# A change to a kernel

A Trainium2 kernel in Tile. Each change is traced through the code before it is run; then its result is given, and at the end why.

## The inputs

From the reference program:

~~~python
D_MODEL = 1024
BATCH = 1
SEQ = 1024
DEPTH = 1
MEM_LEN = 256
N_MLSTM_HEADS = 4
MLSTM_HEAD_DIM = 128
MLSTM_WIDTH = N_MLSTM_HEADS * MLSTM_HEAD_DIM
CONV_WIDTH = 4
MLSTM_CHUNK = 128
N_DIFF_HEADS = 4
DIFF_QK_DIM = 64
DIFF_V_DIM = 2 * DIFF_QK_DIM
DIFF_WIDTH = N_DIFF_HEADS * DIFF_V_DIM
Q_BLOCK = 128
N_MEM_HEADS = 4
MEM_HEAD_DIM = 128
MEM_WIDTH = N_MEM_HEADS * MEM_HEAD_DIM
MIX_WIDTH = MLSTM_WIDTH + DIFF_WIDTH + MEM_WIDTH
IN_WIDTHS = (MLSTM_WIDTH, MLSTM_WIDTH, MLSTM_WIDTH,
             2 * N_DIFF_HEADS * DIFF_QK_DIM, 2 * N_DIFF_HEADS * DIFF_QK_DIM, DIFF_WIDTH, DIFF_WIDTH,
             MEM_WIDTH, MEM_WIDTH)
IN_WIDTH = 4608
NORM_EPS = 1e-6
kernel_name = 'hybrid_mlstm_diffattn_memxattn'
_first_inputs = setup_inputs
_narrow_inputs = setup_inputs
~~~

The reference program's inputs, by name, type and shape:

~~~text
x: float32 [1, 1024, 1024]
mem: float32 [1, 256, 1024]
norm_g: float32 [1, 1024]
w_in: float32 [1, 1024, 4608]
conv_w: float32 [1, 4, 512]
conv_b: float32 [1, 512]
wq_m: float32 [1, 4, 128, 128]
wk_m: float32 [1, 4, 128, 128]
wv_m: float32 [1, 4, 128, 128]
w_if: float32 [1, 1536, 8]
b_if: float32 [1, 8]
mnorm_g: float32 [1, 512]
skip_m: float32 [1, 512]
lam_q1: float32 [1, 64]
lam_k1: float32 [1, 64]
lam_q2: float32 [1, 64]
lam_k2: float32 [1, 64]
dnorm_g: float32 [1, 512]
mem_norm_g: float32 [1, 1024]
w_mem_kv: float32 [1, 1024, 1024]
w_out: float32 [1, 1536, 1024]
final_g: float32 [1024]
~~~

## The kernel

This version passes the check below.

~~~python
from contextlib import ExitStack
import concourse.bass as bass
import concourse.tile as tile
from concourse import mybir
from concourse.masks import make_identity
from concourse._compat import with_exitstack
F32 = mybir.dt.float32
F32R = mybir.dt.float32r
BF16 = mybir.dt.bfloat16
AF = mybir.ActivationFunctionType
ALU = mybir.AluOpType
AX = mybir.AxisListType
P = 128
S = 1024
D = 1024
NB = 8
H = 4
EPS = 1e-6
NEG = -1.0e30
LAM_INIT = 0.2
CS = float(P) ** -0.5
BUFS = {"h": 16, "w": 8, "g": 4, "qk": 12, "vd": 4, "p": 4, "pT": 2, "od": 2}
WIDE = ("qk", "od")
C_XM, C_OM, C_ZM, C_QD, C_KD, C_VD, C_ZD, C_QC, C_ZC = [512 * i for i in range(9)]
@with_exitstack
def hybrid_layer(ctx: ExitStack, tc: tile.TileContext, x, mem, norm_g, w_in, conv_w, conv_b, wq_m, wk_m,
                 wv_m, w_if, b_if, mnorm_g, skip_m, lam_q1, lam_k1, lam_q2, lam_k2, dnorm_g, mem_norm_g,
                 w_mem_kv, w_out, final_g, out, dbg=None):
    nc = tc.nc
    act, dve, pool, pe = nc.scalar, nc.vector, nc.gpsimd, nc.tensor
    load = nc.sync.dma_start
    store = nc.sync.dma_start
    x, mem, w_in, w_mem_kv, w_out, out = x[0], mem[0], w_in[0], w_mem_kv[0], w_out[0], out[0]
    cst = ctx.enter_context(tc.tile_pool(name="cst", bufs=1))
    sm = ctx.enter_context(tc.tile_pool(name="sm", bufs=3))
    ps = ctx.enter_context(tc.tile_pool(name="ps", bufs=2, space=bass.MemoryType.PSUM))
    dr = ctx.enter_context(tc.tile_pool(name="dr", bufs=1, space=bass.MemoryType.DRAM))
    big = ctx.enter_context(tc.tile_pool(name="big", bufs=1))
    def slot(tag, name, dt=F32, n=1024):
        tile_ = big.tile([P, max(n, 1040) if tag in WIDE else n], dt, tag=tag, bufs=BUFS[tag], name=name)
        return tile_[:, :n] if tag in WIDE else tile_
    def half(name):
        return slot("g", name, n=512)
    def pj(name):
        return ps.tile([P, 512], F32, tag="pj", name=name)
    def po(name):
        return ps.tile([P, 512], F32, tag="o", name=name)
    def pbig(name):
        return ps.tile([P, 1024], F32, tag="s", name=name)
    def dump(name, idx, ap):
        if dbg is not None and name in dbg:
            nc.sync.dma_start(out=idx(dbg[name]), in_=ap)
    act.preload_act_table_set("natural_log_exp_and_others")
    ident = cst.tile([P, P], F32, name="ident")
    make_identity(nc, ident)
    identb = cst.tile([P, P], BF16, name="identb")
    dve.tensor_copy(out=identb, in_=ident)
    maskb = cst.tile([P, P], BF16, name="maskb")
    dve.memset(maskb, 0.0)
    pool.affine_select(out=maskb, in_=maskb, pattern=[[-1, P]], compare_op=ALU.is_ge, fill=NEG, base=0,
                       channel_multiplier=1)
    mhalf = cst.tile([P, 8], F32, name="mhalf")
    dve.memset(mhalf, -0.5)
    def rsqrt_mean(dst, ssq, n, width, tag):
        t = sm.tile([P, 8], F32, tag="rs", name=f"rs_{tag}")
        dve.tensor_scalar(out=t[:, :width], in0=ssq, scalar1=1.0 / n, scalar2=EPS, op0=ALU.mult, op1=ALU.add)
        pool.tensor_tensor(out=dst, in0=t[:, :width], in1=mhalf[:, :width], op=ALU.pow)
    def split(dst_hi, dst_lo, src):
        act.activation(dst_hi, src, AF.Copy)
        dve.tensor_tensor(out=dst_lo, in0=src, in1=dst_hi.bitcast(F32), op=ALU.subtract)
    def split_w(hi, lo, raw, lo_eng=None):
        pool.tensor_scalar(out=hi, in0=raw, scalar1=1.0, scalar2=0.0, op0=ALU.mult, op1=ALU.add)
        (lo_eng or dve).tensor_tensor(out=lo, in0=raw, in1=hi.bitcast(F32), op=ALU.subtract)
    def sigmoid(dst, src, tmp):
        act.activation(tmp, src, AF.Exp, scale=-1.0)
        act.activation(tmp, tmp, AF.Ln, bias=1.0)
        act.activation(dst, tmp, AF.Exp, scale=-1.0)
    def load_w_pieces(src3, kk, tag, wtag, rtag, lo_eng):
        raw = slot(rtag, f"{tag}r")
        load(out=raw.rearrange("p (k c) -> p k c", k=kk), in_=src3)
        hi, lo = [slot(t_, f"{tag}{t_}{i}", F32R) for i, t_ in enumerate(wtag if isinstance(wtag, tuple) else (wtag, wtag))]
        split_w(hi, lo, raw, lo_eng)
        return [v.rearrange("p (k c) -> p k c", k=kk) for v in (hi, lo)]
    def load_w(src, c0, tag, wtag="w", rtag="w", lo_eng=None):
        return load_w_pieces(src.rearrange("(k p) c -> p k c", p=P)[:, :, c0:c0 + P], 8, tag, wtag, rtag, lo_eng)
    def load_w256(src, c0, tag, wtag, lo_eng=None):
        v = src.rearrange("(k p) c -> p k c", p=P)
        return [load_w_pieces(v[:, 4 * g:4 * g + 4, c0:c0 + 256], 4, f"{tag}{g}", wtag, "w", lo_eng)
                for g in range(2)]
    def hT_ap(t, k, part, c0, n):
        return hT[t, k // 2, part][:, k % 2, c0:c0 + n]
    def proj_T(w, t, tag):
        acc = pj(tag)
        n = 0
        for k in range(8):
            for wp, hp in ((0, 0), (0, 1), (1, 0)):
                pe.matmul(acc, lhsT=w[wp][:, k, :], rhs=hT_ap(t, k, hp, 0, 512), start=n == 0, stop=n == 23)
                n += 1
        return acc
    def proj_N(w2, b, tag):
        acc = pj(tag)[:, :256]
        n = 0
        for k in range(8):
            for hp, wp in ((0, 0), (0, 1), (1, 0)):
                pe.matmul(acc, lhsT=hT_ap(b // 4, k, hp, (b % 4) * P, P), rhs=w2[k // 4][wp][:, k % 4, :],
                          start=n == 0, stop=n == 23)
                n += 1
        return acc
    Y = dr.tile([NB, P, 8, P], F32, name="Yd")
    def store_y(kt, t, ap):
        store(out=Y[4 * t:4 * t + 4, :, kt, :].rearrange("b p s -> p b s"),
              in_=ap.rearrange("p (b s) -> p b s", b=4))
    def norm_transpose(src, blocks, g_, tag, sink):
        gbc, gsrc = g_
        for b in blocks:
            xt = slot("p", f"{tag}x{b}")
            load(out=xt, in_=src[b * P:(b + 1) * P, :])
            if b == 0 and gsrc is not None:
                load(out=gbc, in_=gsrc[0].partition_broadcast(P))
            xn = slot("pT", f"{tag}n{b}")
            ssq = sm.tile([P, 1], F32, tag="ssq", name=f"{tag}ssq{b}")
            act.activation(xn, xt, AF.Square, accum_out=ssq)
            rstd = sm.tile([P, 1], F32, tag="rstd", name=f"{tag}rstd{b}")
            rsqrt_mean(rstd, ssq, D, 1, f"{tag}{b}")
            dve.scalar_tensor_tensor(out=xn, in0=xt, scalar=rstd, in1=gbc, op0=ALU.mult, op1=ALU.mult)
            pt = pbig(f"{tag}pt{b}")
            for k in range(8):
                pe.transpose(out=pt[:, k * P:(k + 1) * P], in_=xn[:, k * P:(k + 1) * P], identity=ident)
            for k0, kk, dhi, dlo in sink(b):
                split(dhi, dlo, pt[:, k0 * P:(k0 + kk) * P].rearrange("p (k t) -> p k t", k=kk))
    mT = [[slot("vd", f"mT{g}{part}", F32R).rearrange("p (k m) -> p k m", k=4) for part in range(2)]
          for g in range(2)]
    hT = {}
    for t in range(2):
        for kp in range(4):
            for part in range(2):
                hT[t, kp, part] = slot("h", f"hT{t}{kp}{part}", F32R).rearrange("p (k t) -> p k t", k=2)
    def m_sink(b):
        return [[4 * g, 4] + [mT[g][part][:, :, b * P:(b + 1) * P] for part in range(2)] for g in range(2)]
    def x_sink(b):
        c = slice((b % 4) * P, (b % 4 + 1) * P)
        return [[2 * kp, 2] + [hT[b // 4, kp, part][:, :, c] for part in range(2)] for kp in range(4)]
    mgbc = slot("qk", "mgbc")
    gbc = slot("qk", "gbc")
    norm_transpose(mem, range(2), (mgbc, mem_norm_g), "m", m_sink)
    kmh = slot("qk", "kmh", F32R).rearrange("p (h m) -> p h m", h=H)
    kml = slot("qk", "kml", F32R).rearrange("p (h m) -> p h m", h=H)
    vm = slot("qk", "vm").rearrange("p (b c) -> p b c", b=2)
    def km_head(h):
        w = load_w(w_mem_kv, h * P, f"wkm{h}")
        acc = pj(f"km{h}")[:, :256]
        n = 0
        for k in range(8):
            for wp, mp_ in ((0, 0), (0, 1), (1, 0)):
                pe.matmul(acc, lhsT=w[wp][:, k, :], rhs=mT[k // 4][mp_][:, k % 4, :], start=n == 0, stop=n == 23)
                n += 1
        split(kmh[:, h, :], kml[:, h, :], acc)
    def vm_cols(cg):
        w2 = load_w256(w_mem_kv, 512 + 256 * cg, f"wvm{cg}", "qk")
        for b in range(2):
            acc = pj(f"vm{cg}{b}")[:, :256]
            n = 0
            for k in range(8):
                for mp_, wp in ((0, 0), (0, 1), (1, 0)):
                    pe.matmul(acc, lhsT=mT[k // 4][mp_][:, k % 4, b * P:(b + 1) * P],
                              rhs=w2[k // 4][wp][:, k % 4, :], start=n == 0, stop=n == 23)
                    n += 1
            act.activation(vm[:, b, cg * 256:(cg + 1) * 256], acc, AF.Copy)
    wcomb = cst.tile([P, 64], F32, name="wcomb")
    def gate_weights():
        wif = sm.tile([P, 12, 8], F32, tag="wif", bufs=1, name="wif")
        load(out=wif, in_=w_if[0].rearrange("(g p) c -> p g c", p=P))
        wsrc, wt = slot("p", "wsrc"), slot("pT", "wt")
        pc = po("wcp")
        for g, src in enumerate((wq_m, wk_m, wv_m)):
            half_ = slice((g % 2) * 512, (g % 2) * 512 + 512)
            raw, wT = wsrc[:, half_], wt[:, half_]
            load(out=raw.rearrange("p (h e) -> p h e", h=H), in_=src[0].rearrange("h d e -> d h e"))
            pt = po(f"wtp{g}")
            for h in range(H):
                pe.transpose(out=pt[:, h * P:(h + 1) * P], in_=raw[:, h * P:(h + 1) * P], identity=ident)
            act.activation(wT, pt, AF.Copy)
            if g == 1:
                for h in range(H):
                    for i in range(2):
                        pe.matmul(pc[:, h * 8:h * 8 + 8], lhsT=wt[:, i * 512 + h * P:i * 512 + (h + 1) * P],
                                  rhs=wif[:, 4 * i + h, :], start=i == 0, stop=i == 1)
        for h in range(H):
            pe.matmul(pc[:, 32 + h * 8:40 + h * 8], lhsT=wt[:, h * P:(h + 1) * P], rhs=wif[:, 8 + h, :], start=True,
                      stop=True)
        dve.tensor_copy(out=wcomb, in_=pc[:, :64])
    qc, szc = {}, {}
    wc_ = {}
    def cross_weights(h):
        qc[h] = slot("qk", f"qch{h}", F32R), slot("qk", f"qcl{h}", F32R)
        szc[h] = slot("od", f"szc{h}", n=1040)[:, :1024]
        wc_[h] = load_w(w_in, C_QC + h * P, f"wqc{h}"), load_w(w_in, C_ZC + h * P, f"wzc{h}")
    def cross_proj(h, t):
        (qh, ql), sz = qc[h], szc[h]
        c = slice(t * 512, t * 512 + 512)
        split(qh[:, c], ql[:, c], proj_T(wc_[h][0], t, f"qc{h}{t}"))
        acc = proj_T(wc_[h][1], t, f"zc{h}{t}")
        sigmoid(sz[:, c], acc, sz[:, c])
        dve.tensor_tensor(out=sz[:, c], in0=acc, in1=sz[:, c], op=ALU.mult)
    def cross_core(h, t):
        (qh, ql), sz = qc[h], szc[h]
        sc = pbig(f"sc{h}{t}").rearrange("p (b m) -> p b m", b=4)
        for b in range(4):
            tok = slice((4 * t + b) * P, (4 * t + b + 1) * P)
            for n, (a_, b_) in enumerate(((qh, kmh), (qh, kml), (ql, kmh))):
                pe.matmul(sc[:, b, :], lhsT=a_[:, tok], rhs=b_[:, h, :], start=n == 0, stop=n == 2)
        nb = sm.tile([P, 4], F32, tag="cnb", name=f"cnb{h}{t}")
        dve.tensor_reduce(out=nb, in_=sc, op=ALU.max, axis=AX.X)
        dve.tensor_scalar(out=nb, in0=nb, scalar1=-CS, scalar2=None, op0=ALU.mult)
        pr = slot("p", f"cp{h}{t}").rearrange("p (b m) -> p b m", b=4)
        sums = sm.tile([P, 4], F32, tag="csum", name=f"csum{h}{t}")
        for b in range(4):
            act.activation(pr[:, b, :], sc[:, b, :], AF.Exp, scale=CS, bias=nb[:, b:b + 1],
                           accum_out=sums[:, b:b + 1])
        dve.reciprocal(out=sums, in_=sums)
        for b in range(4):
            pool.tensor_scalar(out=pr[:, b, :], in0=pr[:, b, :], scalar1=sums[:, b:b + 1], scalar2=0.0,
                               op0=ALU.mult, op1=ALU.add)
        pT = [slot(t_, f"cpT{t_}{h}{t}", F32R).rearrange("p (m s) -> p m s", m=2) for t_ in ("p", "pT")]
        for m in range(2):
            pt = po(f"cpt{h}{t}{m}")
            for b in range(4):
                pe.transpose(out=pt[:, b * P:(b + 1) * P], in_=pr[:, b, m * P:(m + 1) * P], identity=ident)
            split(pT[0][:, m, :], pT[1][:, m, :], pt)
        acc = po(f"oc{h}{t}")
        for m in range(2):
            for n, (a_, b_) in enumerate(((vmh, 0), (vml, 0), (vmh, 1))):
                pe.matmul(acc, lhsT=a_[:, m, h * P:(h + 1) * P], rhs=pT[b_][:, m, :], start=m == 0 and n == 0,
                          stop=m == 1 and n == 2)
        c = slice(t * 512, t * 512 + 512)
        dve.tensor_tensor(out=sz[:, c], in0=acc, in1=sz[:, c], op=ALU.mult)
        store_y(4 + h, t, sz[:, c])
    def x_block(b):
        norm_transpose(x, (b,), (gbc, norm_g if b == 0 else None), "x", x_sink)
    km_head(0)
    km_head(1)
    x_block(0)
    km_head(2)
    x_block(1)
    km_head(3)
    x_block(2)
    vm_cols(0)
    x_block(3)
    vm_cols(1)
    cross_weights(0)
    x_block(4)
    cross_proj(0, 0)
    x_block(5)
    cross_weights(1)
    x_block(6)
    cross_proj(1, 0)
    x_block(7)
    vmh = slot("qk", "vmh", F32R).rearrange("p (b c) -> p b c", b=2)
    vml = slot("qk", "vml", F32R).rearrange("p (b c) -> p b c", b=2)
    split_w(vmh, vml, vm, pool)
    mn = cst.tile([P, H], F32, name="mn")
    sk = cst.tile([P, H], F32, name="sk")
    cb = cst.tile([P, H], F32, name="cb")
    cw = cst.tile([P, 4, H], F32, name="cw")
    bif = cst.tile([P, 8], F32, name="bif")
    load(out=mn, in_=mnorm_g[0].rearrange("(h p) -> p h", p=P))
    load(out=sk, in_=skip_m[0].rearrange("(h p) -> p h", p=P))
    load(out=cb, in_=conv_b[0].rearrange("(h p) -> p h", p=P))
    for k in range(4):
        load(out=cw[:, k, :], in_=conv_w[0][k].rearrange("(h p) -> p h", p=P))
    load(out=bif, in_=b_if[0].partition_broadcast(P))
    dnc = cst.tile([P, H], F32, name="dnc")
    load(out=dnc, in_=dnorm_g[0].rearrange("(h p) -> p h", p=P))
    dve.tensor_scalar(out=dnc, in0=dnc, scalar1=1.0 - LAM_INIT, scalar2=None, op0=ALU.mult)
    lamt = slot("p", "lamt")
    lamv = lamt[:, :256].rearrange("p (i e) -> p i e", i=4)
    for i, v in enumerate((lam_q1, lam_k1, lam_q2, lam_k2)):
        load(out=lamv[:, i, :], in_=v[0].partition_broadcast(P))
    nlam = cst.tile([P, 1], F32, name="nlam")
    lt = lamt[:, 256:384].rearrange("p (i e) -> p i e", i=2)
    ls = cst.tile([P, 2], F32, name="ls")
    for i in range(2):
        dve.tensor_tensor(out=lt[:, i, :], in0=lamv[:, 2 * i, :], in1=lamv[:, 2 * i + 1, :], op=ALU.mult)
    dve.tensor_reduce(out=ls, in_=lt, op=ALU.add, axis=AX.X)
    act.activation(ls, ls, AF.Exp)
    dve.tensor_tensor(out=nlam, in0=ls[:, 1:2], in1=ls[:, 0:1], op=ALU.subtract)
    dve.tensor_scalar(out=nlam, in0=nlam, scalar1=LAM_INIT, scalar2=None, op0=ALU.subtract)
    gate_weights()
    cross_proj(0, 1)
    cross_proj(1, 1)
    for h in range(H):
        if h > 1:
            cross_weights(h)
            for t in range(2):
                cross_proj(h, t)
        if h == H - 1:
            wvd0 = load_w256(w_in, C_VD, "wvd0", "w")
        for t in range(2):
            cross_core(h, t)
    lo64, hi64 = slice(0, 64), slice(64, 128)
    QA, KA, KB, od_, ssq_, zg = {}, {}, {}, {}, {}, {}
    def diff_proj(h):
        w = load_w(w_in, C_QD + h * P, f"wqd{h}")
        q = QA[h] = [slot("qk", f"QA{h}{m}", F32R) for m in range(2)]
        for t in range(2):
            c = slice(t * 512, t * 512 + 512)
            acc = proj_T(w, t, f"qd{h}{t}")
            for m, src, oth in ((0, lo64, hi64), (1, hi64, lo64)):
                act.activation(q[m][src, c], acc[src], AF.Copy)
                dve.tensor_tensor(out=q[m][oth, c], in0=acc[src], in1=q[m][src, c].bitcast(F32), op=ALU.subtract)
        w = load_w(w_in, C_KD + h * P, f"wkd{h}")
        ka = KA[h] = [slot("qk", f"KA{h}{m}", F32R) for m in range(2)]
        kb = KB[h] = [slot("qk", f"KB{h}{m}", F32R) for m in range(2)]
        for t in range(2):
            c = slice(t * 512, t * 512 + 512)
            acc = proj_T(w, t, f"kd{h}{t}")
            for m, src, oth in ((0, lo64, hi64), (1, hi64, lo64)):
                for dst in (src, oth):
                    act.activation(ka[m][dst, c], acc[src], AF.Copy)
                for dst in (src, oth):
                    dve.tensor_tensor(out=kb[m][dst, c], in0=acc[src], in1=ka[m][src, c].bitcast(F32),
                                      op=ALU.subtract)
    def diff_block(h, j):
        if h not in od_:
            od_[h] = slot("od", f"od{h}", n=1040)[:, :1024].rearrange("p (b c) -> p b c", b=NB)
            ssq_[h] = sm.tile([P, NB], F32, tag="dssq", name=f"dssq{h}")
        od, ssq = od_[h], ssq_[h]
        n = (j + 1) * P
        nb = sm.tile([P, 2], F32, tag="dnb", name=f"dnb{h}{j}")
        sums = sm.tile([P, 2], F32, tag="dsum", name=f"dsum{h}{j}")
        pp = []
        for m in range(2):
            sc = pbig(f"ds{h}{j}{m}")
            lhs = QA[h][m][:, j * P:(j + 1) * P]
            for c0 in range(0, n, 512):
                w_ = min(512, n - c0)
                last = c0 + w_ == n
                pe.matmul(sc[:, c0:c0 + w_], lhsT=lhs, rhs=KA[h][m][:, c0:c0 + w_], start=True, stop=False)
                pe.matmul(sc[:, c0:c0 + w_], lhsT=lhs, rhs=KB[h][m][:, c0:c0 + w_], start=False, stop=not last)
                if last:
                    pe.matmul(sc[:, n - P:n], lhsT=identb, rhs=maskb, start=False, stop=True)
            dve.tensor_reduce(out=nb[:, m:m + 1], in_=sc[:, :n], op=ALU.max, axis=AX.X)
            dve.tensor_scalar(out=nb[:, m:m + 1], in0=nb[:, m:m + 1], scalar1=-0.125, scalar2=None, op0=ALU.mult)
            p_ = slot("p", f"dp{h}{j}{m}")
            act.activation(p_[:, :n], sc[:, :n], AF.Exp, scale=0.125, bias=nb[:, m:m + 1], accum_out=sums[:, m:m + 1])
            pp.append(p_)
        dve.reciprocal(out=sums, in_=sums)
        dve.tensor_tensor(out=sums[:, 1:2], in0=sums[:, 1:2], in1=nlam, op=ALU.mult)
        pool.tensor_scalar(out=pp[1][:, :n], in0=pp[1][:, :n], scalar1=sums[:, 1:2], scalar2=0.0, op0=ALU.mult,
                           op1=ALU.add)
        dve.scalar_tensor_tensor(out=pp[0][:, :n], in0=pp[0][:, :n], scalar=sums[:, 0:1], in1=pp[1][:, :n],
                                 op0=ALU.mult, op1=ALU.add)
        pT = slot("pT", f"dpT{h}{j}")
        for g in range(0, j + 1, 4):
            cnt = min(4, j + 1 - g)
            pt = po(f"dpt{h}{j}{g}")
            for i in range(cnt):
                pe.transpose(out=pt[:, i * P:(i + 1) * P], in_=pp[0][:, (g + i) * P:(g + i + 1) * P], identity=ident)
            if g:
                dve.tensor_copy(out=pT[:, g * P:(g + cnt) * P], in_=pt[:, :cnt * P])
            else:
                act.activation(pT[:, g * P:(g + cnt) * P], pt[:, :cnt * P], AF.Copy)
        acc = po(f"dov{h}{j}")[:, :P]
        for i in range(j + 1):
            pe.matmul(acc, lhsT=pT[:, i * P:(i + 1) * P], rhs=vd[h][:, i, :], start=i == 0, stop=i == j)
        dve.tensor_copy(out=od[:, j, :], in_=acc)
        sq = sm.tile([P, P], F32, tag="dsq", name=f"dsq{h}{j}", bufs=2)
        act.activation(sq, acc, AF.Square, accum_out=ssq[:, j:j + 1])
    def diff_z(h):
        w = load_w(w_in, C_ZD + h * P, f"wzd{h}")
        for t in range(2):
            acc = proj_T(w, t, f"zd{h}{t}")
            sg = zg[h, t] = half(f"szd{h}{t}")
            sigmoid(sg, acc, sg)
            dve.scalar_tensor_tensor(out=sg, in0=acc, scalar=dnc[:, h:h + 1], in1=sg, op0=ALU.mult, op1=ALU.mult)
    def diff_finish(h):
        od = od_[h]
        rstd = sm.tile([P, NB], F32, tag="drstd", name=f"drstd{h}")
        rsqrt_mean(rstd, ssq_[h], P, NB, f"d{h}")
        for j in range(NB):
            pool.tensor_scalar(out=od[:, j, :], in0=od[:, j, :], scalar1=rstd[:, j:j + 1], scalar2=0.0,
                               op0=ALU.mult, op1=ALU.add)
        for t in range(2):
            sg = zg[h, t]
            pt = po(f"dot{h}{t}")
            for i in range(4):
                pe.transpose(out=pt[:, i * P:(i + 1) * P], in_=od[:, 4 * t + i, :], identity=ident)
            dve.tensor_tensor(out=sg, in0=pt, in1=sg, op=ALU.mult)
            store_y(h, t, sg)
            dump("yd", lambda a: a[h][:, t * 512:t * 512 + 512], sg)
    vd = [slot("vd", f"vd{h}").rearrange("p (b c) -> p b c", b=NB) for h in range(H)]
    def vd_cols(cg, w2=None):
        w2 = w2 or load_w256(w_in, C_VD + 256 * cg, f"wvd{cg}", "w")
        for b in range(NB):
            acc = proj_N(w2, b, f"vd{cg}{b}")
            act.activation(vd[2 * cg][:, b, :], acc[:, :P], AF.Copy)
            dve.tensor_copy(out=vd[2 * cg + 1][:, b, :], in_=acc[:, P:])
    vd_cols(0, wvd0)
    vd_cols(1)
    diff_proj(0)
    for h in range(H):
        for i, j in enumerate((3, 4, 2, 5, 1, 6, 0, 7)):
            diff_block(h, j)
            if h and i == 2:
                diff_finish(h - 1)
        if h + 1 < H:
            diff_proj(h + 1)
        diff_z(h)
    xm, xcv = [], []
    for h in range(H):
        xm.append(slot("qk" if h < 3 else "vd", f"xm{h}"))
        xcv.append(slot("qk" if h < 3 else "vd", f"xcv{h}"))
    wkm, wvm, wqs = slot("qk", "wkm"), slot("qk", "wvm"), slot("qk", "wqs")
    wkc = wkm[:, :544].rearrange("p (h e) -> p h e", h=H)
    wvc = wvm[:, :544].rearrange("p (h e) -> p h e", h=H)
    wq = wqs[:, :512].rearrange("p (h e) -> p h e", h=H)
    SG = wqs[:, 512:].rearrange("p (b k c) -> p b k c", b=NB, k=8)
    def mlstm_weights():
        load(out=wq, in_=wq_m[0].rearrange("h d e -> d h e"))
        load(out=wkc[:, :, :P], in_=wk_m[0].rearrange("h d e -> d h e"))
        load(out=wvc[:, :, :P], in_=wv_m[0].rearrange("h d e -> d h e"))
        for i, dst in enumerate((wkc, wvc)):
            pool.tensor_scalar(out=dst[:, :, P:], in0=wcomb[:, 32 * i:32 * i + 32].rearrange("p (h c) -> p h c", h=H),
                               scalar1=1.0, scalar2=0.0, op0=ALU.mult, op1=ALU.add)
    QKd = dr.tile([NB, P, 2, H, P], F32, name="QKd")
    SKd = dr.tile([NB, P, H, P], F32, name="SKd")
    KVd = dr.tile([NB, P, 1024], F32, name="KVd")
    SOd = [dr.tile([P, 512], F32, name=f"SOd{b}") for b in range(NB)]
    SZd = [dr.tile([4, P, 512], F32, name=f"SZd{t}") for t in range(2)]
    def xm_proj(h):
        w = load_w(w_in, C_XM + h * P, f"wxm{h}")
        for t in range(2):
            act.activation(xm[h][:, t * 512:(t + 1) * 512], proj_T(w, t, f"xm{h}{t}"), AF.Copy)
        xc = xcv[h]
        act.activation(xc, xm[h], AF.Identity, scale=cw[:, 3, h:h + 1], bias=cb[:, h:h + 1])
        for k in range(3):
            d = 3 - k
            dve.scalar_tensor_tensor(out=xc[:, d:], in0=xm[h][:, :S - d], scalar=cw[:, k, h:h + 1], in1=xc[:, d:],
                                     op0=ALU.mult, op1=ALU.add)
        sg = slot("p", f"xsg{h}")
        sigmoid(sg, xc, sg)
        dve.tensor_tensor(out=xc, in0=xc, in1=sg, op=ALU.mult)
        dump("xcv", lambda a: a[h], xc)
    def qk_head(h):
        xh, xl = slot("qk", f"xh{h}", F32R), slot("qk", f"xl{h}", F32R)
        split(xh, xl, xcv[h])
        for t in range(2):
            c = slice(t * 512, t * 512 + 512)
            tmp = slot("qk", f"qkt{h}{t}")
            for i in range(2):
                acc = po(f"qk{h}{t}{i}")
                for n, (a_, b_) in enumerate(((0, xh), (0, xl), (1, xh))):
                    pe.matmul(acc, lhsT=wqk[a_][:, i, h, :], rhs=b_[:, c], start=n == 0, stop=n == 2)
                act.activation(tmp[:, i * 512:(i + 1) * 512], acc, AF.Copy, scale=1.0 if i else CS)
            for i in range(2):
                store(out=QKd[4 * t:4 * t + 4, :, i, h, :].rearrange("b p s -> p b s"),
                      in_=tmp[:, i * 512:(i + 1) * 512].rearrange("p (b s) -> p b s", b=4))
        tmp = slot("od", f"skx{h}", n=1040)[:, :1024]
        pool.tensor_scalar(out=tmp, in0=xcv[h], scalar1=sk[:, h:h + 1], scalar2=0.0, op0=ALU.mult, op1=ALU.add)
        store(out=SKd[:, :, h, :].rearrange("b p s -> p b s"), in_=tmp.rearrange("p (b s) -> p b s", b=NB))
    def kv_block(b):
        tok = slice(b * P, (b + 1) * P)
        kv = slot("od", f"kv{b}", n=1040)[:, :1024]
        v4 = kv[:, 512:].rearrange("p (g h c) -> p g h c", g=2, h=2)
        sgv = SG[:, b].rearrange("p (s g h) c -> p s g h c", s=2, g=2)
        pk = [po(f"ka{b}{g}")[:, :272].rearrange("p (h c) -> p h c", h=2) for g in range(2)]
        pv = pbig(f"vb{b}")
        for h in range(H):
            pe.matmul(pk[h // 2][:, h % 2, :], lhsT=xcv[h][:, tok], rhs=wkc[:, h, :], start=True, stop=True)
        for h in range(H):
            o = (h // 2) * 512 + (h % 2) * 136
            pe.matmul(pv[:, o:o + 136], lhsT=xm[h][:, tok], rhs=wvc[:, h, :], start=True, stop=True)
        vb = pv.rearrange("p (g r) -> p g r", g=2)[:, :, :272].rearrange("p g (h c) -> p g h c", h=2)
        for g in range(2):
            act.activation(kv[:, g * 256:(g + 1) * 256].rearrange("p (h c) -> p h c", h=2), pk[g][:, :, :P], AF.Copy)
            dve.tensor_copy(out=sgv[:, 0, g], in_=pk[g][:, :, P:])
        dve.tensor_copy(out=v4, in_=vb[:, :, :, :P])
        dve.tensor_copy(out=sgv[:, 1], in_=vb[:, :, :, P:])
        store(out=KVd[b], in_=kv)
    def om_cols(cg, w2, blocks):
        for b in blocks:
            acc = proj_N(w2, b, f"om{cg}{b}")
            so = half(f"so{cg}{b}")[:, :256]
            sigmoid(so, acc, so)
            store(out=SOd[b][:, cg * 256:(cg + 1) * 256], in_=so)
    RBd = dr.tile([2, H, S], F32, name="RBd")
    DCd = dr.tile([H, NB], F32, name="DCd")
    dec = cst.tile([P, H, NB], F32, name="dec")
    colA = cst.tile([P, NB, H], F32, name="colA")
    colW = cst.tile([P, NB, H], F32, name="colW")
    colE = cst.tile([P, NB, H], F32, name="colE")
    def gates():
        G = cst.tile([P, NB, 8], F32, name="G")
        dve.tensor_reduce(out=G, in_=SG.rearrange("p b k c -> p b c k"), op=ALU.add, axis=AX.X)
        dve.tensor_tensor(out=G, in0=G, in1=bif.unsqueeze(1).broadcast_to([P, NB, 8]), op=ALU.add)
        dump("G", lambda a: a, G.rearrange("p b c -> p (b c)"))
        LF = cst.tile([P, NB, H], F32, name="LF")
        L2 = cst.tile([P, NB, H], F32, name="L2")
        act.activation(L2, G[:, :, 4:], AF.Abs)
        act.activation(L2, L2, AF.Exp, scale=-1.0)
        act.activation(L2, L2, AF.Ln, bias=1.0)
        dve.tensor_scalar(out=LF, in0=G[:, :, 4:], scalar1=0.0, scalar2=None, op0=ALU.min)
        dve.tensor_tensor(out=LF, in0=LF, in1=L2, op=ALU.subtract)
        pf, pi = pbig("pf"), pbig("pi")
        for b in range(NB):
            pe.transpose(out=pf[0:H, b * P:(b + 1) * P], in_=LF[:, b, :], identity=ident)
        for b in range(NB):
            pe.transpose(out=pi[0:H, b * P:(b + 1) * P], in_=G[:, b, 0:H], identity=ident)
        rb, rA = slot("vd", "rb"), slot("vd", "rA")
        rM, rd = slot("p", "rM"), slot("p", "rd")
        rneg, rint = slot("p", "rneg"), slot("p", "rint")
        cs_ = slot("pT", "cs")
        rows = lambda a: a[0:H]
        chk = lambda a: a[0:H].rearrange("p (b s) -> p b s", b=NB)
        pool.memset(rows(rd), 1.0)
        pool.memset(chk(rd)[:, :, 0:1], 0.0)
        pool.memset(cs_[0:96], 0.0)
        pool.memset(rows(rneg), 0.0)
        dve.tensor_tensor_scan(out=rows(rb), data0=rows(rd), data1=pf[0:H], initial=0.0, op0=ALU.mult, op1=ALU.add)
        dve.tensor_tensor(out=rows(rA), in0=pi[0:H], in1=rows(rb), op=ALU.subtract)
        act.activation(chk(rneg)[:, 1:, 0], chk(rb)[:, :NB - 1, P - 1], AF.Copy)
        dve.tensor_tensor_scan(out=rows(rM), data0=rows(rneg), data1=rows(rA), initial=0.0, op0=ALU.add, op1=ALU.max)
        mp = cst.tile([H, NB], F32, name="mp")
        pool.memset(mp, 0.0)
        dve.tensor_tensor(out=mp[:, 1:], in0=chk(rb)[:, :NB - 1, P - 1], in1=chk(rM)[:, :NB - 1, P - 1], op=ALU.add)
        dve.tensor_tensor(out=chk(rint), in0=mp.unsqueeze(2).broadcast_to([H, NB, P]), in1=chk(rM), op=ALU.subtract)
        act.activation(rows(rint), rows(rint), AF.Exp)
        act.activation(rows(rd), rows(rM), AF.Copy, scale=-1.0)
        store(out=RBd[0], in_=rows(rd))
        store(out=RBd[1], in_=rows(rint))
        decr = cst.tile([H, NB], F32, name="decr")
        dve.tensor_copy(out=decr, in_=chk(rint)[:, :, P - 1])
        store(out=DCd, in_=decr)
        load(out=dec, in_=DCd.partition_broadcast(P))
        act.activation(cs_[0:H], rows(rA), AF.Copy)
        dve.tensor_tensor(out=cs_[32:32 + H].rearrange("p (b s) -> p b s", b=NB), in0=chk(rA),
                          in1=chk(rM)[:, :, P - 1:P].broadcast_to([H, NB, P]), op=ALU.subtract)
        dve.tensor_tensor(out=cs_[64:64 + H], in0=rows(rb), in1=rows(rM), op=ALU.add)
        pcol = pbig("pcol")
        for b in range(NB):
            pe.transpose(out=pcol[:, b * P:b * P + 96], in_=cs_[0:96, b * P:(b + 1) * P], identity=ident[0:96, 0:96])
        pcv = pcol.rearrange("p (b s) -> p b s", b=NB)
        dve.tensor_copy(out=colA, in_=pcv[:, :, 0:H])
        act.activation(colW, pcv[:, :, 32:32 + H], AF.Exp)
        act.activation(colE, pcv[:, :, 64:64 + H], AF.Exp, scale=-1.0)
    mlstm_weights()
    for h in range(H):
        xm_proj(h)
    wom = load_w256(w_in, C_OM, "wom0", "w")
    for b in range(NB):
        kv_block(b)
    diff_finish(H - 1)
    gates()
    wqk = [slot("qk", f"wqk{part}", F32R).rearrange("p (i h e) -> p i h e", i=2, h=H) for part in range(2)]
    for i, src in enumerate((wq, wkc[:, :, :P])):
        split_w(wqk[0][:, i], wqk[1][:, i], src)
    for h in range(H):
        qk_head(h)
    om_cols(0, wom, range(NB))
    om_cols(1, load_w256(w_in, C_OM + 256, "wom1", "w"), range(NB))
    wzm = [load_w(w_in, C_ZM + h * P, f"wzm{h}", "w", "p") for h in range(H)]
    def zm_half(t):
        for h in range(H):
            acc = proj_T(wzm[h], t, f"zm{h}{t}")
            sg = half(f"szm{h}{t}")
            sigmoid(sg, acc, sg)
            dve.tensor_tensor(out=sg, in0=acc, in1=sg, op=ALU.mult)
            store(out=SZd[t][:, :, h * P:(h + 1) * P].rearrange("b p s -> p b s"),
                  in_=sg.rearrange("p (b s) -> p b s", b=4))
    fg = slot("p", "fg")
    load(out=fg, in_=final_g.partition_broadcast(P))
    hs = lambda a, h, o=0, n=P, st=P: a[:, o + h * st:o + h * st + n]
    ymr_ = {}
    ct_ = {-1: None}
    uu, sk_, soz_ = {}, {}, {}
    def chunk(c):
        tok = slice(c * P, (c + 1) * P)
        kv = slot("qk", f"kvc{c}", n=1032)
        v1 = kv[:, 512:].rearrange("p (h s) -> p h s", h=H)
        load(out=kv[:, :512], in_=KVd[c, :, :512])
        load(out=v1[:, :, :P], in_=KVd[c, :, 512:].rearrange("p (h s) -> p h s", h=H))
        pool.memset(v1[:, :, P:], 1.0)
        t1 = slot("qk", f"t1{c}")
        load(out=t1, in_=QKd[c].rearrange("p g h s -> p (g h s)"))
        rbc = slot("qk", f"rbc{c}")
        for g in range(2):
            load(out=rbc[:, g * 512:(g + 1) * 512].rearrange("p (h s) -> p h s", h=H),
                 in_=RBd[g, :, tok].partition_broadcast(P))
        wc_ = slot("od", f"wc{c}", n=1032)
        t2 = t3 = rbc
        pS = po(f"pS{c}")
        for h in range(H):
            pe.matmul(hs(pS, h), lhsT=hs(t1, h, 512), rhs=hs(t1, h), start=True, stop=True)
        for h in range(H):
            dve.tensor_scalar(out=hs(t3, h), in0=hs(rbc, h), scalar1=colA[:, c, h:h + 1], scalar2=None, op0=ALU.add)
        pool.affine_select(out=t3[:, :512].rearrange("p (h s) -> p h s", h=H),
                           in_=t3[:, :512].rearrange("p (h s) -> p h s", h=H), pattern=[[0, H], [1, P]],
                           compare_op=ALU.is_ge, fill=NEG, base=0, channel_multiplier=-1)
        act.activation(t3[:, :512], t3[:, :512], AF.Exp)
        dve.tensor_tensor(out=t2[:, :512], in0=pS, in1=t3[:, :512], op=ALU.mult)
        dve.tensor_tensor(out=t2[:, 512:], in0=t1[:, :512], in1=t2[:, 512:], op=ALU.mult)
        wav = wc_[:, :516].rearrange("p (h s) -> p h s", h=H)
        for h in range(H):
            pool.tensor_scalar(out=wav[:, h, :], in0=hs(kv, h, 512, 129, 130), scalar1=colW[:, c, h:h + 1],
                               scalar2=0.0, op0=ALU.mult, op1=ALU.add)
        ct = ct_[c - 1]
        two = lambda a: [a[:, g * 512:g * 512 + 260].rearrange("p (h s) -> p h s", h=2) for g in range(2)]
        pn = two(pbig(f"pn{c}"))
        for h in range(H):
            o = pn[h // 2][:, h % 2, :129]
            if c:
                pe.matmul(o, lhsT=hs(t2, h, 512), rhs=ct[:, h, :], start=True, stop=False)
            pe.matmul(o, lhsT=hs(t2, h), rhs=hs(kv, h, 512, 129, 130), start=c == 0, stop=True)
        if c < NB - 1:
            pu = two(pbig(f"pu{c}"))
            for h in range(H):
                pe.matmul(pu[h // 2][:, h % 2, :129], lhsT=hs(kv, h), rhs=wav[:, h, :], start=True, stop=True)
            cn = ct_[c] = wc_[:, 516:].rearrange("p (h s) -> p h s", h=H)
            if c == 0:
                for g in range(2):
                    dve.tensor_copy(out=cn[:, 2 * g:2 * g + 2, :], in_=pu[g][:, :, :129])
            else:
                for h in range(H):
                    dve.scalar_tensor_tensor(out=cn[:, h, :], in0=ct[:, h, :], scalar=dec[:, h, c:c + 1],
                                             in1=pu[h // 2][:, h % 2, :129], op0=ALU.mult, op1=ALU.add)
        r = sm.tile([P, 2, 2], F32, tag="mr", name=f"mr{c}")
        for g in range(2):
            act.activation(r[:, g], pn[g][:, :, 128], AF.Abs)
        r4 = r.rearrange("p g h -> p (g h)")
        dve.tensor_tensor(out=r4, in0=r4, in1=colE[:, c, :], op=ALU.max)
        dve.reciprocal(out=r4, in_=r4)
        uu[c] = t1
        u = t1[:, :512]
        for h in range(H):
            act.activation(hs(u, h), pn[h // 2][:, h % 2, :P], AF.Copy, scale=r4[:, h:h + 1])
    def chunk_out(c):
        u, ym = uu[c][:, :512], uu[c][:, 512:]
        soz = slot("qk", f"soz{c}")
        load(out=soz[:, :512], in_=SOd[c])
        load(out=soz[:, 512:], in_=SZd[c // 4][c % 4])
        skx = half(f"skc{c}")
        load(out=skx, in_=SKd[c].rearrange("p h s -> p (h s)"))
        dve.tensor_tensor(out=u, in0=u, in1=soz[:, :512], op=ALU.mult)
        mv = sm.tile([P, H, 2], F32, tag="mv", name=f"mv{c}")
        for h in range(H):
            st = sm.tile([P, 6], F32, tag="bst", name=f"bst{c}{h}")
            dve.bn_stats(out=st, in_=hs(u, h))
            dve.bn_aggr(out=mv[:, h, :], in_=st)
        rst = sm.tile([P, H], F32, tag="mrs", name=f"mrs{c}")
        dve.tensor_scalar(out=rst, in0=mv[:, :, 1], scalar1=EPS, scalar2=None, op0=ALU.add)
        pool.tensor_tensor(out=rst, in0=rst, in1=mhalf[:, :H], op=ALU.pow)
        for h in range(H):
            dve.tensor_scalar(out=hs(u, h), in0=hs(u, h), scalar1=mv[:, h, 0:1], scalar2=rst[:, h:h + 1], op0=ALU.subtract,
                              op1=ALU.mult)
        pt = po(f"mt{c}")
        for h in range(H):
            pe.transpose(out=hs(pt, h), in_=hs(u, h), identity=ident)
        for h in range(H):
            dve.scalar_tensor_tensor(out=hs(ym, h), in0=hs(pt, h), scalar=mn[:, h:h + 1], in1=hs(skx, h),
                                     op0=ALU.mult, op1=ALU.add)
        dve.tensor_tensor(out=ym, in0=ym, in1=soz[:, 512:], op=ALU.mult)
        dump("ym", lambda a: a[c], ym)
        ymr = ymr_[c] = slot("pT", f"ymr{c}", F32R)
        split(ymr[:, :512], ymr[:, 512:], ym)
    wo = {}
    KORD = (2, 3, 4, 5, 0, 1)
    def load_wo(kps):
        wov = w_out.rearrange("(k p) c -> p k c", p=P)
        for kp in kps:
            for nh in range(2):
                raw = slot("p", f"wor{kp}{nh}")
                load(out=raw.rearrange("p (k c) -> p k c", k=2),
                     in_=wov[:, 2 * kp:2 * kp + 2, nh * 512:(nh + 1) * 512])
                for part in range(2):
                    wo[kp, nh, part] = slot("w" if kp > 3 else "h", f"wo{kp}{nh}{part}", F32R)
                hi, lo = wo[kp, nh, 0], wo[kp, nh, 1]
                act.activation(hi, raw, AF.Copy)
                (pool if nh else dve).tensor_tensor(out=lo, in0=raw, in1=hi.bitcast(F32), op=ALU.subtract)
    yp_ = {}
    def out_prefetch(c):
        yr = slot("p", f"yr{c}")
        load(out=yr, in_=Y[c].rearrange("p k s -> p (k s)"))
        yh, yl = yp_[c] = slot("vd", f"yh{c}", F32R), slot("vd", f"yl{c}", F32R)
        split(yh, yl, yr)
    def out_block(c):
        (yh, yl), ymr = yp_[c], ymr_[c]
        xr = slot("qk", f"xr{c}")
        load(out=xr, in_=x[c * P:(c + 1) * P, :])
        fs = sm.tile([P, 2], F32, tag="fssq", name=f"fssq{c}")
        accs = [pj(f"op{c}{nh}") for nh in range(2)]
        for kps, nhs in (((KORD[:4], (0, 1)), (KORD[4:], (0, 1))) if c == 0 else ((KORD, (0,)), (KORD, (1,)))):
            for nh in nhs:
                for kp in kps:
                    for k in (2 * kp, 2 * kp + 1):
                        yp = [hs(ymr, k), hs(ymr, k, 512)] if k < 4 else [hs(yh, k - 4), hs(yl, k - 4)]
                        for n, (a_, b_) in enumerate(((0, 0), (0, 1), (1, 0))):
                            pe.matmul(accs[nh], lhsT=yp[a_], rhs=wo[kp, nh, b_][:, (k % 2) * 512:(k % 2) * 512 + 512],
                                      start=k == 2 * KORD[0] and n == 0, stop=k == 2 * KORD[-1] + 1 and n == 2)
        for nh in range(2):
            acc = accs[nh]
            cs = slice(nh * 512, (nh + 1) * 512)
            dve.tensor_tensor(out=xr[:, cs], in0=acc, in1=xr[:, cs], op=ALU.add)
            act.activation(acc, xr[:, cs], AF.Square, accum_out=fs[:, nh:nh + 1])
        fr = sm.tile([P, 1], F32, tag="rstd", name=f"frstd{c}")
        dve.tensor_tensor(out=fr, in0=fs[:, 0:1], in1=fs[:, 1:2], op=ALU.add)
        rsqrt_mean(fr, fr, D, 1, f"f{c}")
        for nh in range(2):
            cs = slice(nh * 512, (nh + 1) * 512)
            dve.scalar_tensor_tensor(out=xr[:, cs], in0=xr[:, cs], scalar=fr, in1=fg[:, cs], op0=ALU.mult, op1=ALU.mult)
            store(out=out[c * P:(c + 1) * P, cs], in_=xr[:, cs])
    chunk(0)
    chunk(1)
    zm_half(0)
    chunk_out(0)
    load_wo(KORD[:2])
    zm_half(1)
    load_wo(KORD[2:3])
    out_prefetch(0)
    load_wo(KORD[3:4])
    out_prefetch(1)
    load_wo(KORD[4:])
    chunk(2)
    chunk_out(1)
    for c in range(NB):
        if 0 < c and c + 2 < NB:
            chunk(c + 2)
        if 0 < c < NB - 1:
            chunk_out(c + 1)
        if 1 < c + 1 < NB:
            out_prefetch(c + 1)
        out_block(c)
_INS = ['x', 'mem', 'norm_g', 'w_in', 'conv_w', 'conv_b', 'wq_m', 'wk_m', 'wv_m', 'w_if', 'b_if', 'mnorm_g', 'skip_m',
        'lam_q1', 'lam_k1', 'lam_q2', 'lam_k2', 'dnorm_g', 'mem_norm_g', 'w_mem_kv', 'w_out', 'final_g']
_OUTS = [((1, 1024, 1024), 'float32')]
def kernel(**inputs):
    import numpy as _np
    import concourse.bacc as _bacc
    import concourse.tile as _tile
    from concourse import mybir as _mybir
    from concourse.bass_utils import run_bass_kernel_spmd as _run
    nc = _bacc.Bacc("TRN2", target_bir_lowering=False, num_devices=1)
    arrays, args = {}, []
    for name in _INS:
        a = _np.ascontiguousarray(inputs[name])
        arrays[f"in_{name}_dram"] = a
        args.append(nc.dram_tensor(f"in_{name}_dram", a.shape, _mybir.dt.from_np(a.dtype), kind="ExternalInput").ap())
    for i, (shape, dtype) in enumerate(_OUTS):
        dt = _mybir.dt.from_np(_np.dtype(dtype))
        args.append(nc.dram_tensor(f"out_{i}_dram", shape, dt, kind="ExternalOutput").ap())
    with _tile.TileContext(nc, schedule_with_timeline_sim=True) as tc:
        hybrid_layer(tc, *args)
    r = _run(nc, [arrays], core_ids=[0])
    got = tuple(r.results[0][f"out_{i}_dram"] for i in range(len(_OUTS)))
    return got[0]
~~~

## The check

Each version is built for the chip and then run in the instruction-level simulator with its race detector on. The run must end, and the outputs must be finite and agree with the reference within bounds. A version can fail by a data race, a semaphore race, a deadlock, NaN or inf, wrong values, a read of memory that it has not written, or a refusal by the build. The simulator fills memory that was never written with NaN and refuses most reads of bytes that still belong to an earlier tile. Tile gives a tile its slot at its first write; tiles of one tag take their slots in the order in which the code first writes them, while other ready work may be reordered; a deadlock over slots is found when the kernel is built.

## Change 1, to the kernel above

~~~diff
--- before.py
+++ after.py
@@ -19,6 +19,7 @@
 NEG = -1.0e30
 LAM_INIT = 0.2
 CS = float(P) ** -0.5
+AHEAD = 1
 BUFS = {"h": 16, "w": 8, "g": 4, "qk": 12, "vd": 4, "p": 4, "pT": 2, "od": 2}
 WIDE = ("qk", "od")
 C_XM, C_OM, C_ZM, C_QD, C_KD, C_VD, C_ZD, C_QC, C_ZC = [512 * i for i in range(9)]
@@ -75,18 +76,46 @@
         act.activation(tmp, src, AF.Exp, scale=-1.0)
         act.activation(tmp, tmp, AF.Ln, bias=1.0)
         act.activation(dst, tmp, AF.Exp, scale=-1.0)
-    def load_w_pieces(src3, kk, tag, wtag, rtag, lo_eng):
-        raw = slot(rtag, f"{tag}r")
-        load(out=raw.rearrange("p (k c) -> p k c", k=kk), in_=src3)
-        hi, lo = [slot(t_, f"{tag}{t_}{i}", F32R) for i, t_ in enumerate(wtag if isinstance(wtag, tuple) else (wtag, wtag))]
-        split_w(hi, lo, raw, lo_eng)
+    stream, raws = [], {}
+    def plan_w(src, c0, tag, wide=False, wtag="w", rtag="w"):
+        v = src.rearrange("(k p) c -> p k c", p=P)
+        for g in range(2 if wide else 1):
+            ap = v[:, 4 * g:4 * g + 4, c0:c0 + 256] if wide else v[:, :, c0:c0 + P]
+            stream.append((f"{tag}{g}" if wide else tag, ap, 4 if wide else 8, wtag, rtag))
+    for h in range(H):
+        plan_w(w_mem_kv, h * P, f"wkm{h}")
+    for cg in range(2):
+        plan_w(w_mem_kv, 512 + 256 * cg, f"wvm{cg}", True, "qk")
+    for h in range(H):
+        plan_w(w_in, C_QC + h * P, f"wqc{h}")
+        plan_w(w_in, C_ZC + h * P, f"wzc{h}")
+    for cg in range(2):
+        plan_w(w_in, C_VD + 256 * cg, f"wvd{cg}", True)
+    for h in range(H):
+        for c0, n_, hh in ((C_QD, "wqd", h), (C_KD, "wkd", h), (C_ZD, "wzd", h - 1)):
+            if hh >= 0:
+                plan_w(w_in, c0 + hh * P, f"{n_}{hh}")
+    plan_w(w_in, C_ZD + 3 * P, "wzd3")
+    for h in range(H):
+        plan_w(w_in, C_XM + h * P, f"wxm{h}")
+    for cg in range(2):
+        plan_w(w_in, C_OM + 256 * cg, f"wom{cg}", True)
+    for h in range(H):
+        plan_w(w_in, C_ZM + h * P, f"wzm{h}", False, "w", "p")
+    def fetch_w(n):
+        while len(raws) < min(n, len(stream)):
+            tag, ap, kk, _, rtag = stream[len(raws)]
+            raw = raws[tag] = slot(rtag, f"{tag}r")
+            load(out=raw.rearrange("p (k c) -> p k c", k=kk), in_=ap)
+    def load_w(tag):
+        i = [e[0] for e in stream].index(tag)
+        fetch_w(i + 1 + AHEAD)
+        kk, wtag = stream[i][2:4]
+        hi, lo = [slot(wtag, f"{tag}{part}", F32R) for part in range(2)]
+        split_w(hi, lo, raws[tag])
         return [v.rearrange("p (k c) -> p k c", k=kk) for v in (hi, lo)]
-    def load_w(src, c0, tag, wtag="w", rtag="w", lo_eng=None):
-        return load_w_pieces(src.rearrange("(k p) c -> p k c", p=P)[:, :, c0:c0 + P], 8, tag, wtag, rtag, lo_eng)
-    def load_w256(src, c0, tag, wtag, lo_eng=None):
-        v = src.rearrange("(k p) c -> p k c", p=P)
-        return [load_w_pieces(v[:, 4 * g:4 * g + 4, c0:c0 + 256], 4, f"{tag}{g}", wtag, "w", lo_eng)
-                for g in range(2)]
+    def load_w256(tag):
+        return [load_w(f"{tag}{g}") for g in range(2)]
     def hT_ap(t, k, part, c0, n):
         return hT[t, k // 2, part][:, k % 2, c0:c0 + n]
     def proj_T(w, t, tag):
@@ -141,13 +170,13 @@
         c = slice((b % 4) * P, (b % 4 + 1) * P)
         return [[2 * kp, 2] + [hT[b // 4, kp, part][:, :, c] for part in range(2)] for kp in range(4)]
     mgbc = slot("qk", "mgbc")
-    gbc = slot("qk", "gbc")
+    gbc = slot("od", "gbc")
     norm_transpose(mem, range(2), (mgbc, mem_norm_g), "m", m_sink)
     kmh = slot("qk", "kmh", F32R).rearrange("p (h m) -> p h m", h=H)
     kml = slot("qk", "kml", F32R).rearrange("p (h m) -> p h m", h=H)
     vm = slot("qk", "vm").rearrange("p (b c) -> p b c", b=2)
     def km_head(h):
-        w = load_w(w_mem_kv, h * P, f"wkm{h}")
+        w = load_w(f"wkm{h}")
         acc = pj(f"km{h}")[:, :256]
         n = 0
         for k in range(8):
@@ -156,7 +185,7 @@
                 n += 1
         split(kmh[:, h, :], kml[:, h, :], acc)
     def vm_cols(cg):
-        w2 = load_w256(w_mem_kv, 512 + 256 * cg, f"wvm{cg}", "qk")
+        w2 = load_w256(f"wvm{cg}")
         for b in range(2):
             acc = pj(f"vm{cg}{b}")[:, :256]
             n = 0
@@ -194,7 +223,7 @@
     def cross_weights(h):
         qc[h] = slot("qk", f"qch{h}", F32R), slot("qk", f"qcl{h}", F32R)
         szc[h] = slot("od", f"szc{h}", n=1040)[:, :1024]
-        wc_[h] = load_w(w_in, C_QC + h * P, f"wqc{h}"), load_w(w_in, C_ZC + h * P, f"wzc{h}")
+        wc_[h] = load_w(f"wqc{h}"), load_w(f"wzc{h}")
     def cross_proj(h, t):
         (qh, ql), sz = qc[h], szc[h]
         c = slice(t * 512, t * 512 + 512)
@@ -294,13 +323,13 @@
             for t in range(2):
                 cross_proj(h, t)
         if h == H - 1:
-            wvd0 = load_w256(w_in, C_VD, "wvd0", "w")
+            wvd0 = load_w256("wvd0")
         for t in range(2):
             cross_core(h, t)
     lo64, hi64 = slice(0, 64), slice(64, 128)
     QA, KA, KB, od_, ssq_, zg = {}, {}, {}, {}, {}, {}
     def diff_proj(h):
-        w = load_w(w_in, C_QD + h * P, f"wqd{h}")
+        w = load_w(f"wqd{h}")
         q = QA[h] = [slot("qk", f"QA{h}{m}", F32R) for m in range(2)]
         for t in range(2):
             c = slice(t * 512, t * 512 + 512)
@@ -308,7 +337,7 @@
             for m, src, oth in ((0, lo64, hi64), (1, hi64, lo64)):
                 act.activation(q[m][src, c], acc[src], AF.Copy)
                 dve.tensor_tensor(out=q[m][oth, c], in0=acc[src], in1=q[m][src, c].bitcast(F32), op=ALU.subtract)
-        w = load_w(w_in, C_KD + h * P, f"wkd{h}")
+        w = load_w(f"wkd{h}")
         ka = KA[h] = [slot("qk", f"KA{h}{m}", F32R) for m in range(2)]
         kb = KB[h] = [slot("qk", f"KB{h}{m}", F32R) for m in range(2)]
         for t in range(2):
@@ -367,7 +396,7 @@
         sq = sm.tile([P, P], F32, tag="dsq", name=f"dsq{h}{j}", bufs=2)
         act.activation(sq, acc, AF.Square, accum_out=ssq[:, j:j + 1])
     def diff_z(h):
-        w = load_w(w_in, C_ZD + h * P, f"wzd{h}")
+        w = load_w(f"wzd{h}")
         for t in range(2):
             acc = proj_T(w, t, f"zd{h}{t}")
             sg = zg[h, t] = half(f"szd{h}{t}")
@@ -390,7 +419,7 @@
             dump("yd", lambda a: a[h][:, t * 512:t * 512 + 512], sg)
     vd = [slot("vd", f"vd{h}").rearrange("p (b c) -> p b c", b=NB) for h in range(H)]
     def vd_cols(cg, w2=None):
-        w2 = w2 or load_w256(w_in, C_VD + 256 * cg, f"wvd{cg}", "w")
+        w2 = w2 or load_w256(f"wvd{cg}")
         for b in range(NB):
             acc = proj_N(w2, b, f"vd{cg}{b}")
             act.activation(vd[2 * cg][:, b, :], acc[:, :P], AF.Copy)
@@ -428,7 +457,7 @@
     SOd = [dr.tile([P, 512], F32, name=f"SOd{b}") for b in range(NB)]
     SZd = [dr.tile([4, P, 512], F32, name=f"SZd{t}") for t in range(2)]
     def xm_proj(h):
-        w = load_w(w_in, C_XM + h * P, f"wxm{h}")
+        w = load_w(f"wxm{h}")
         for t in range(2):
             act.activation(xm[h][:, t * 512:(t + 1) * 512], proj_T(w, t, f"xm{h}{t}"), AF.Copy)
         xc = xcv[h]
@@ -546,7 +575,7 @@
     mlstm_weights()
     for h in range(H):
         xm_proj(h)
-    wom = load_w256(w_in, C_OM, "wom0", "w")
+    wom = load_w256("wom0")
     for b in range(NB):
         kv_block(b)
     diff_finish(H - 1)
@@ -557,8 +586,8 @@
     for h in range(H):
         qk_head(h)
     om_cols(0, wom, range(NB))
-    om_cols(1, load_w256(w_in, C_OM + 256, "wom1", "w"), range(NB))
-    wzm = [load_w(w_in, C_ZM + h * P, f"wzm{h}", "w", "p") for h in range(H)]
+    om_cols(1, load_w256("wom1"), range(NB))
+    wzm = [load_w(f"wzm{h}") for h in range(H)]
     def zm_half(t):
         for h in range(H):
             acc = proj_T(wzm[h], t, f"zm{h}{t}")
~~~

### Trace

**Step 1. The diff by hunk.**
- `AHEAD = 1` is a new constant.
- `load_w_pieces`, the old `load_w` and the old `load_w256` go. `plan_w` fills the list `stream`; `fetch_w` allocates raw tiles (tag `"w"`, or `"p"` for wzm) and loads them; the new `load_w(tag)` fetches through index i+1, then allocates hi and lo.
- `gbc` moves from tag `"qk"` (12 slots) to tag `"od"` (2 slots).
- `km_head`, `vm_cols`, `cross_weights`, `wvd0`, `diff_proj`, `diff_z`, `vd_cols`, `xm_proj`, `wom`, `om_cols(1, ...)` and `wzm` now call by tag name.
- No shape, PSUM tag or hand-written semaphore changes.

**Step 2. Does the plan follow the order of use, with the same sources?**
The plan gives wkm0..3, wvm00, wvm01, wvm10, wvm11, wqc0, wzc0, wqc1, wzc1, wqc2, wzc2, wqc3, wzc3, wvd00, wvd01, wvd10, wvd11. `load_w256("wvd0")` asks for `wvd00` and `wvd01`, which match `f"{tag}{g}"`. In the diff-attention part the calls run `diff_proj(0)`, `diff_proj(1)`, `diff_z(0)`, `diff_proj(2)`, `diff_z(1)`, `diff_proj(3)`, `diff_z(2)`, `diff_z(3)`. The plan emits wqd0, wkd0, then wqd1, wkd1, wzd0, and so on, ending with wzd3. Then wxm0..3, wom00..wom11, wzm0..3 follow. Slices are `[:, 4g:4g+4, c0:c0+256]` or `[:, :, c0:c0+P]`, as before. Every `raws[tag]` is loaded before `split_w` reads it. Values are therefore unchanged.

**Step 3. Operands.**
`split_w(hi, lo, raws[tag])` keeps the pool `tensor_scalar` and the dve `tensor_tensor`, all in SBUF with 1024 elements on each side. `vm` still passes `pool` explicitly through `split_w(vmh, vml, vm, pool)`. Nothing new reaches an engine that the operands do not suit.

**Step 4. Does `gbc` in `"od"` block `szc`?**
The first writes in `"od"` are gbc (x_block(0)), szc0 (`cross_proj(0, 0)`) and szc1 (`cross_proj(1, 0)`). With two slots, szc1 needs gbc's slot, which is free only after the `scalar_tensor_tensor` of `x_block(7)`, later in the code. Does x_block(7) need anything that waits for szc1? Its tiles are `xx7` in `"p"`, `xn7` in `"pT"`, small `sm` tiles, `pbig` in tag `"s"`, and hT tiles already held. None of these tags has a tile behind szc1 at that point, and its inputs are x and gbc. It can go ahead of the waiting `sigmoid`, so this edge alone is late but not circular. The width is 1040 for all of `"od"`, so the size fits.

**Step 5. Tag `"w"` (8 slots), first trips.**
The order of first writes is now raw wkm0, raw wkm1, hi wkm0, lo wkm0, raw wkm2, hi wkm1, lo wkm1. At lo wkm1 at most raw wkm1, raw wkm2, the pair of wkm0 and the pair of wkm1 are held: 6. That fits. For wvm the pairs are in `"qk"`, and only raws are in `"w"`. This stretch has room.

**Step 6. Tag `"w"` at the cross weights.**
The readers fix the lifetimes. The pairs of wqc0 and wzc0 are read by `cross_proj(0, 0)` and last by `cross_proj(0, 1)`, which stands after `gate_weights()`. The pairs of wqc1 and wzc1 last until `cross_proj(1, 1)`.
- `cross_weights(0)`: after `load_w("wzc0")`, 4 pair tiles are held, plus raw wqc1, which that call fetched: 5.
- `load_w("wqc1")`: `fetch_w` adds raw wzc1: 6. Then hi and lo of wqc1: 8. Its split releases raw wqc1: 7.
- `load_w("wzc1")`: `fetch_w(i + 1 + AHEAD)` adds raw wqc2, the next in `stream`: 8.
- Next in the tag is hi wzc1, the ninth.

The eight holders are wqc0 hi and lo, wzc0 hi and lo, wqc1 hi and lo, raw wzc1 and raw wqc2. Raw wzc1 goes only after hi and lo of wzc1 are made from it. Raw wqc2 goes only after the split of wqc2, whose tiles are behind hi wzc1 in this tag. The pair of wqc1 needs `cross_proj(1, 1)`. The remaining way out is the last reads in `cross_proj(0, 1)`.

**Step 7. Can `cross_proj(0, 1)` run early and free wqc0?**
The old count also overfilled: 6 pair tiles, raw wzc1 and hi wzc1 make 8, and lo wzc1 was the ninth. That disagreement with 8 has to be resolved. There, hi wzc1 existed, so the first matmul of `zc10`, with `(wp, hp) = (0, 0)`, could write its `"pj"` tile. `"pj"` has `bufs=2`. Once `qc10` was evacuated, `qc01` could take the other bank, use wqc0 with hT[1] and finish. The pair of wqc0 was then released, lo wzc1 got a slot, and the rest of `zc10` followed. The old code passed by exactly this one slot.

Now hi wzc1 has no slot. The first matmul of `proj_T(wc_[1][1], 0, "zc10")` reads `w[0][:, 0, :]`, which is hi wzc1, so tile `zc10` is never first written. The order of first writes in `"pj"` is qc00, zc00, qc10, zc10, qc01, zc01. Tile `qc01` comes behind `zc10` although a bank is free, so no matmul of `cross_proj(0, 1)` can start.

The cycle is: hi wzc1 waits for a release of wqc0 or wzc0; those wait for the matmuls of `qc01` and `zc01`; `qc01` waits for the first write of `zc10`; `zc10` waits for hi wzc1.

**Step 8. Does any reordering break it?**
Could raw wqc2 be loaded later than hi wzc1? Its DMA is issued in `fetch_w`, before `split_w` of wzc1, and both are in tag `"w"`, so its first write comes first. Could the pair of wqc1 be released? `cross_proj(1, 1)` uses `"pj"` behind `zc01`, so it cannot. Could timing help? All eight holders are fixed by readers, not by durations. The cycle holds on every schedule. The gbc move frees a `"qk"` slot only and does nothing for `"w"`.

**Step 9. Remaining places, briefly.**
At wzm the raws are in `"p"`, and the fourth call fetches nothing further, because `min(n, len(stream))` stops it. The four wzm pairs fill 8 slots once wom1's tiles are released, with no raw in `"w"` beside them. The places between depend on the build getting past step 7.

**Step 10. Weighing.**
Names, sources and values agree, and the gbc move only delays szc1. The prefetched raw wqc2 takes the eighth slot, which hi wzc1 needed, and the order in `"pj"` closes the circle. This is certain rather than possible, and it would be met while the kernel is built, before any value is computed. The forecast is a deadlock over slots.

Verdict before the run: it deadlocks (chance of passing: 4 in 100).

### Result

The version deadlocked.

~~~text
DeadlockException: Deadlock detected!
Tile wzc10_665 (needed by I-667, InstTensorScalarPtr from kernel.py::73) is waiting for a slot of tag 'w' of pool 'big' (bufs=8); all of that tag's slots are held by wqc00_534, wqc01_535, wqc10_659, wqc11_660, wqc2r_663, wzc00_540, wzc01_541, wzc1r_657.
If the tiles on a line above must be live at the same time, raise bufs= for their tag or give some of them another tag.
  line 779, in kernel: with _tile.TileContext(nc, schedule_with_timeline_sim=True) as tc:
~~~

## Trying a fix

Steps 6 and 7 found this: wzc10 is the ninth tile of tag 'w', behind wzc1r, wqc2r and the six tiles of wqc0, wzc0 and wqc1. A repair can give wzc1's pair slots elsewhere; 'qk', which gbc left, has them and keeps the prefetch.

~~~diff
--- before.py
+++ after.py
@@ -89,5 +89,5 @@
     for h in range(H):
         plan_w(w_in, C_QC + h * P, f"wqc{h}")
-        plan_w(w_in, C_ZC + h * P, f"wzc{h}")
+        plan_w(w_in, C_ZC + h * P, f"wzc{h}", False, "qk" if h == 1 else "w")
     for cg in range(2):
         plan_w(w_in, C_VD + 256 * cg, f"wvd{cg}", True)
~~~

Tag "w" then peaks at eight here: three pairs, raw wzc1 and raw wqc2; its next tile comes after cross_proj(1, 1). In "qk", kmh, kml, vm, four q tiles, wzc1's pair, vmh and vml make 11 of 12; the wvm pairs are gone by then. Later prefetches fit on a recount. The remaining risk is szc1 in "od": it needs x_block(7) to run ahead to release gbc. Chance of passing: 87 in 100.

The patched version passed the check.

The run confirms that wzc1's pair in `"qk"` ends the deadlock on tag `"w"`; the patched version was not run on a chip. The patch cures the fault. The prefetch of raw wqc2 and the one-ahead rule stay whole; what it gives up is two `"qk"` slots until `cross_proj(1, 1)`. It leaves `gbc` in `"od"`, so szc1 still needs `x_block(7)` to run ahead. The move of `gbc` was not tested alone.

## Why change 1 failed

The rule that decides the case is stated under the check: tiles of one tag are first written in code order, and a deadlock over slots is found when the kernel is built. It applies twice, in `"w"` and in `"pj"`; the link through `"pj"` follows from the code and is not printed by the message.

Before the change these lines were protected because `load_w` fetched no later raw tile: the hi tile of wzc1 still had a slot, and only its lo tile waited.

On a chip. The build stops while the instructions are being ordered, so no program exists and nothing reaches a chip.

The trace in hindsight. Step 6 decided it, with the ninth tile of the tag as the one that waits. Step 7 supplied the order in `"pj"` and resolved why the overfull count of the earlier kernel still passed. Both hold, and step 8 agrees with the result. For the build, the passing run of the patched version settles the later stretches of step 9 and the move of `gbc` in step 4, since it keeps both. No second fault showed.

To carry over. When a prefetch puts a later raw tile into the same tag as the tiles being made, count the slots at the fullest call, and check whether the releases that must come depend, directly or through the order of first writes in any tag, on the tile that has no slot.
